# A change to a kernel

A Trainium2 kernel in Tile. Each change is traced through the code before it is run; then its result is given, and at the end why.

## The inputs

From the reference program:

~~~python
D_MODEL = 1024
BATCH = 1
SEQ = 1024
DEPTH = 1
DEC_BATCH = 8
DEC_SEQ = 4
PAST_LEN = 8192
PAGE_SIZE = 128
N_META = 16
D_FF = 2816
GLA_HEADS = 4
GLA_DK = D_MODEL // (2 * GLA_HEADS)
GLA_DV = D_MODEL // GLA_HEADS
GLA_GATE_RANK = 16
GLA_GATE_TAU = 16.0
GLA_CHUNK = 64
S5_WIDTH = D_MODEL
S5_GROUP = 16
S5_GROUPS = S5_WIDTH // S5_GROUP
S5_STATE = 64
EPS = 1e-6
IN_SPLITS = (GLA_HEADS * GLA_DK, GLA_HEADS * GLA_DK, GLA_HEADS * GLA_DV, GLA_HEADS * GLA_DV,
             GLA_GATE_RANK, S5_WIDTH, D_MODEL, D_MODEL)
IN_COLS = sum(IN_SPLITS)
kernel_name = "gla_s5_gated_hybrid_step"
F32 = jnp.float32
_first_inputs = setup_inputs
_narrow_inputs = setup_inputs
~~~

The reference program's inputs, by name, type and shape:

~~~text
x_prompt: float32 [1, 1024, 1024]
x_sample: float32 [8, 4, 1024]
state_gla: float32 [1, 8, 4, 128, 256]
state_s5_re: float32 [1, 8, 64, 64]
state_s5_im: float32 [1, 8, 64, 64]
meta_tokens: float32 [16, 1024]
norm_ffn1: float32 [1, 1024]
ffn1_w_gate: float32 [1, 1024, 2816]
ffn1_w_up: float32 [1, 1024, 2816]
ffn1_w_down: float32 [1, 2816, 1024]
norm_mix: float32 [1, 1024]
w_in: float32 [1, 1024, 6160]
gla_w_gate_up: float32 [1, 16, 512]
gla_b_gate: float32 [1, 512]
gla_norm: float32 [1, 1024]
gla_w_out: float32 [1, 1024, 1024]
s5_a_re: float32 [1, 64, 64]
s5_a_im: float32 [1, 64, 64]
s5_log_dt: float32 [1, 64]
s5_b_re: float32 [1, 64, 64, 16]
s5_b_im: float32 [1, 64, 64, 16]
s5_c_re: float32 [1, 64, 16, 64]
s5_c_im: float32 [1, 64, 16, 64]
s5_d: float32 [1, 64, 16]
s5_w_glu_a: float32 [1, 1024, 1024]
s5_w_glu_b: float32 [1, 1024, 1024]
w_out: float32 [1, 1024, 1024]
norm_ffn2: float32 [1, 1024]
ffn2_w_gate: float32 [1, 1024, 2816]
ffn2_w_up: float32 [1, 1024, 2816]
ffn2_w_down: float32 [1, 2816, 1024]
norm_final: float32 [1024]
~~~

## The kernel

This version passes the check below. Parts that the changes do not touch are left out, as marked.

~~~python
from contextlib import ExitStack
import numpy as np
import concourse.bass as bass
from concourse import mybir
from concourse.masks import make_identity
P = 128
FT, FR, I32 = mybir.dt.float32, mybir.dt.float32r, mybir.dt.int32
AF, OP = mybir.ActivationFunctionType, mybir.AluOpType
EPS = 1e-6
GATE_TAU = 16.0
QSCALE = 128 ** -0.5
MAGIC = 12582912.0
TWO_PI_HI = 6.28125
TWO_PI_LO = 0.0019353071795864769
class Ops:
    def __init__(self, nc):
        self.nc = nc
    def tt(self, out, a, b, op, eng=None):
        (eng or self.nc.vector).tensor_tensor(out=out, in0=a, in1=b, op=op)
    def mul(self, out, a, b, eng=None):
        self.tt(out, a, b, OP.mult, eng)
    def add(self, out, a, b, eng=None):
        self.tt(out, a, b, OP.add, eng)
    def sub(self, out, a, b, eng=None):
        self.tt(out, a, b, OP.subtract, eng)
    def ts(self, out, a, s1, op0, s2=None, op1=None, eng=None):
        kw = {} if op1 is None else dict(op1=op1)
        (eng or self.nc.vector).tensor_scalar(out=out, in0=a, scalar1=s1, scalar2=s2, op0=op0, **kw)
    def stt(self, out, a, s, b, op0, op1):
        self.nc.vector.scalar_tensor_tensor(out=out, in0=a, scalar=s, in1=b, op0=op0, op1=op1)
    def cmul(self, ore, oim, ar, ai, br, bi, t1, t2, engs=None):
        e1, e2 = engs or (None, None)
        self.mul(t1, ar, br, e1)
        self.mul(t2, ai, bi, e2)
        self.mul(ore, ar, bi, e1)
        self.mul(oim, ai, br, e2)
        self.add(oim, ore, oim, e2)
        self.sub(ore, t1, t2, e1)
def s5_expm1(o, T, x, pfx):
    t, k, r, p, m, s = (T(pfx + n) for n in ("t", "k", "r", "p", "m", "s"))
# ... lines 41 to 55 left out
    o.mul(m, p, s)
    return s, m
def s5_base(o, nc, T, are, aim, ldt, shape_b):
    s, m = yield from s5_expm1(o, T, ldt, "d")
    dt = T("dt")
    o.add(dt, s, m)
    dtb = dt if shape_b is None else dt.to_broadcast(shape_b)
    x, y = T("x"), T("y")
    o.mul(x, are, dtb)
# ... lines 65 to 89 left out
    for _ in range(3):
# ... lines 91 to 93 left out
        o.ts(wi, wi, 2.0, OP.mult)
        o.sub(wr, t2, t1)
    yield
    Er, Ei, cr, ci, den = (T(n) for n in ("Er", "Ei", "cr", "ci", "den"))
    o.stt(Er, er, 1.0, wr, OP.add, OP.mult)
    o.add(Er, Er, er)
# ... lines 100 to 106 left out
    o.mul(t2, Ei, aim)
    o.add(cr, t1, t2)
    o.mul(cr, cr, den)
    o.mul(t1, Ei, are)
    o.mul(t2, Er, aim)
    o.sub(ci, t1, t2)
    o.mul(ci, ci, den)
    return dict(er=er, wr=wr, wi=wi, Er=Er, Ei=Ei, cr=cr, ci=ci)
def s5_powers(o, apr, api, L, br):
    (t1, t2) = L
    n = 1
    while n < 8:
        h = min(n, 8 - n)
        o.cmul(apr[:, n + 1:n + 1 + h], api[:, n + 1:n + 1 + h],
               apr[:, 1:1 + h], api[:, 1:1 + h],
               br(apr[:, n:n + 1], h), br(api[:, n:n + 1], h), t1[:, :h], t2[:, :h])
        n += h
        yield
class S5:
    NT = 146
    def __init__(self, ctx, tc, nc, A, ps_sm, par, ident, dram):
        self.tc, self.nc, self.A, self.ps_sm = tc, nc, A, ps_sm
        self.par, self.ident, self.dram = par, ident, dram
        self.o = Ops(nc)
        self.bp = ctx.enter_context(tc.tile_pool(name="s5base", bufs=1))
        b = self.bp
        self.apr = b.tile([P, 9, 32], FT, name="apr")
        self.api = b.tile([P, 9, 32], FT, name="api")
        self.cf = [b.tile([P, 32], FT, name=f"cf{i}") for i in range(2)]
        self.r8 = b.tile([P, 32], FT, name="r8")
        self.wp = [b.tile([P, 8, 32], FT, name=f"wp{i}") for i in range(2)]
        self.delta = b.tile([P, 16], FT, name="delta")
        self.pg = b.tile([64, 129], FT, name="pg")
        nc.sync.dma_start(self.pg, A["par2"])
        self.Ad = [dram.tile([8, 64, 64], FT, name=f"Ad{i}") for i in range(2)]
        self.kd = [dram.tile([P, 8, 16], FT, name=f"kd{i}") for i in range(8)]
        self.ub = [dram.tile([P, 8, self.NT], FT, name=f"ub{i}") for i in range(8)]
        self.yb = [dram.tile([P, 8, 138], FT, name=f"yb{i}") for i in range(8)]
    def base(self):
        nc, o, par, A = self.nc, self.o, self.par, self.A
        idv = self.ident.rearrange("p (g c) -> p g c", c=16)
        o.add(self.delta, idv[:, 0], idv[:, 1])
        for g in range(2, 8):
            o.add(self.delta, self.delta, idv[:, g])
        yield
        with self.tc.tile_pool(name="s5t", bufs=1) as tp:
            T = lambda n: tp.tile([P, 32], FT, name="a" + n)
# ... lines 154 to 158 left out
            nc.gpsimd.memset(self.api[:, 0], 0.0)
            nc.vector.tensor_copy(self.cf[0], d["cr"])
            nc.vector.tensor_copy(self.cf[1], d["ci"])
            L = [tp.tile([P, 4, 32], FT, name=f"L{i}") for i in range(2)]
            yield from s5_powers(o, self.apr, self.api, L, lambda a, h: a.to_broadcast([P, h, 32]))
            yield
            o.ts(self.r8, d["er"], 1.0, OP.add)
# ... lines 166 to 172 left out
            for i in range(-3, 8):
                dst = w if i < 0 else [self.wp[0][:, i], self.wp[1][:, i]]
                if i < 0 or i > 0:
                    o.mul(t1, src[0], src[0])
                    o.mul(t2, src[1], src[1])
                    o.stt(dst[1], src[0], 2.0, src[1], OP.mult, OP.mult)
                    o.sub(dst[0], t1, t2)
                    o.mul(t1, dst[0], dst[0])
                    o.mul(t2, dst[1], dst[1])
# ... lines 182 to 190 left out
        with self.tc.tile_pool(name="s5t2", bufs=1) as tp:
            pg = self.pg
            def T2(n):
                one = n in ("dt",) or (n[0] == "d" and n != "den")
                return tp.tile([64, 1 if one else 64], FT, name="b" + n)
            d = yield from s5_base(o, nc, T2, pg[:, 0:64], pg[:, 64:128], pg[:, 128:129], [64, 64])
            pr = [tp.tile([64, 9, 64], FT, name=f"pr{i}") for i in range(2)]
            o.ts(pr[0][:, 1], d["Er"], 1.0, OP.add)
            nc.vector.tensor_copy(pr[1][:, 1], d["Ei"])
            L = [tp.tile([64, 4, 64], FT, name=f"LL{i}") for i in range(2)]
            yield from s5_powers(o, pr[0], pr[1], L, lambda a, h: a.to_broadcast([64, h, 64]))
            yield
            cp = [tp.tile([64, 8, 64], FT, name=f"cp{i}") for i in range(2)]
            crb, cib = (d[n][:, None, :].to_broadcast([64, 4, 64]) for n in ("cr", "ci"))
            nc.vector.tensor_copy(cp[0][:, 0], d["cr"])
            nc.vector.tensor_copy(cp[1][:, 0], d["ci"])
            for l in (1, 4):
                r = slice(l, l + 4)
                o.cmul(cp[0][:, r], cp[1][:, r], pr[0][:, r], pr[1][:, r], crb, cib, L[0], L[1])
                yield
            for i in range(2):
                for l in range(8):
                    nc.sync.dma_start(self.Ad[i][7 - l], cp[i][:, l])
            yield
    def open_u(self, ctx, pool):
        self.up = pool(ctx, "s5u")
        self.u_done = set()
        self.ust = [self.up.tile([P, 8, self.NT], FT, name=n, bufs=2 if n == "U" else 1) for n in ("U", "ust")]
        for t in self.ust:
            self.nc.gpsimd.memset(t[:, 4:8, 0:8], 0.0)
            self.nc.gpsimd.memset(t[:, 0:4, 138:146], 0.0)
    def open_pools(self, ctx, pool):
        self.tp = pool(ctx, "s5tab", bufs=2)
        self.wk = b = pool(ctx, "s5wk")
        nc, A = self.nc, self.A
        self.h0 = b.tile([P, 64, 8], FT, name="h0")
        self.xs = [b.tile([P, 32, 8], FT, name=f"xs{i}") for i in range(2)]
        self.fin = b.tile([P, 64], FT, name="fin")
        self.blk = [b.tile([P, 4, 32], FT, name=f"blk{i}") for i in range(2)]
# ... lines 230 to 232 left out
        self.toep = [self.wk.tile([P, 8, P], FT, name=f"toep{i}") for i in range(2)]
        for t in self.toep:
            nc.gpsimd.memset(t, 0.0)
    def put_u(self, k, t0, n, ps, last):
        nc = self.nc
        st = self.ust[min(k, 1)]
        npr = min(1024, t0 + n) - t0
        c0 = 10 + t0 // 8
        nc.scalar.activation(out=st[:, :, c0:c0 + npr // 8],
                             in_=ps[:, 0:npr].rearrange("p (n s) -> p s n", s=8), func=AF.Copy)
        if last:
            smp = ps[:, npr:npr + 32].rearrange("p (n s) -> p s n", s=4)
            nc.scalar.activation(out=st[:, 0:4, 0:8], in_=smp, func=AF.Copy)
            nc.scalar.activation(out=st[:, 4:8, 138:146], in_=smp, func=AF.Copy)
            nc.scalar.activation(out=st[:, :, 8:10],
                                 in_=ps[:, npr + 32:npr + 48].rearrange("p (n s) -> p s n", s=8), func=AF.Copy)
            nc.scalar.dma_start(self.ub[k], st)
            self.u_done.add(k)
    def load_ab(self, k):
        nc, A = self.nc, self.A
        js = slice(4 * k, 4 * k + 4)
        t = [self.wk.tile([P, 4, 130], FT, name=f"st{i}").rearrange("p j n -> p (j n)")[:, :512] for i in range(4)]
        for i in range(2):
            nc.sync.dma_start(t[i], self.Ad[i][:, 8 * k:8 * k + 8, :].rearrange("s g p -> s (g p)")[None, :, :]
                              .to_broadcast([16, 8, 512]))
            nc.sync.dma_start(t[2 + i], A[("s5bT_re", "s5bT_im")[i]][:, 512 * k:512 * k + 512][:, None, :]
                              .to_broadcast([16, 8, 512]))
        return t[0:2], t[2:4]
    def load_cb(self, k):
        nc, A = self.nc, self.A
        js = slice(4 * k, 4 * k + 4)
        self.cb = [self.tp.tile([P, 4, 16], FT, name=f"cb{i}", bufs=1) for i in range(4)]
        for c, n in zip(self.cb, ("s5c_re", "s5c_im", "s5b_re", "s5b_im")):
            nc.sync.dma_start(c, A[n][:, js])
    def tables(self, k):
        nc, o, tp = self.nc, self.o, self.tp
        js = slice(4 * k, 4 * k + 4)
        v, g = nc.vector, nc.gpsimd
        cb = self.cb
        def ct():
            return [tp.tile([P, 4, 9, 16], FT, name=f"ct{i}", bufs=1) for i in range(2)]
        ca = [tp.tile([P, 4, 9, 16], FT, name=f"ca{i}", bufs=1) for i in range(2)]
        t = ct()
        sh = [P, 4, 9, 16]
        cr, ci = (cb[i][:, :, None, :].to_broadcast(sh) for i in range(2))
        ar, ai = (x[:, :, js].rearrange("p l j -> p j l")[:, :, :, None].to_broadcast(sh) for x in (self.apr, self.api))
        o.mul(ca[1], ci, ar, g)
        o.mul(t[0], cr, ar)
        o.mul(t[1], ci, ai)
        yield
        o.sub(ca[0], t[0], t[1])
        o.mul(t[0], cr, ai)
        o.add(ca[1], ca[1], t[0])
        u = [tp.tile([P, 4, 16], FT, name=f"bu{i}", bufs=1) for i in range(4)]
        fr, fi = (self.cf[i][:, js, None].to_broadcast([P, 4, 16]) for i in range(2))
        br, bi = cb[2:]
        o.mul(u[0], fr, br)
        o.mul(u[1], fi, bi)
        o.mul(u[2], fr, bi)
        o.mul(u[3], fi, br)
        for h in range(2):
            r = slice(64 * h, 64 * h + 64)
            o.sub(self.blk[0][r, :, 16 * h:16 * h + 16], u[0][r], u[1][r])
            o.stt(self.blk[1][r, :, 16 * h:16 * h + 16], u[2][r], -1.0, u[3][r], OP.mult, OP.subtract)
        yield
# ... lines 298 to 302 left out
                                 start=(i == 0), stop=(i == 1))
        cx = tp.tile([P, 8, P], FT, name="cx")
        cxv = cx.rearrange("p (j h) x -> p h j x", h=2)
        for h in range(2):
            r = slice(64 * h, 64 * h + 64)
            src = [ca[i][r, :, 1:9].rearrange("p j l c -> p j (l c)") for i in range(2)]
            nc.scalar.activation(out=cxv[0:64, h], in_=src[0], func=AF.Copy)
            nc.scalar.activation(out=cxv[64:128, h], in_=src[1], func=AF.Copy, scale=-1.0)
        yield
        kl = tp.tile([P, 8, 16], FT, name="kl", bufs=1)
        nc.scalar.activation(out=kl.rearrange("p l c -> p (l c)"), in_=pk[:, :P], func=AF.Copy)
        o.stt(kl[:, 0], self.delta, self.par[:, 44 + k:45 + k], kl[:, 0], OP.mult, OP.add)
        nc.sync.dma_start(self.kd[k], kl)
        rot = [tp.tile([P, 4, 130], FT, name=f"rot{i}") for i in range(2)]
        v.memset(rot[0][:, :, 0:1], 1.0)
        v.memset(rot[1][:, :, 0:1], 0.0)
        q = [c.rearrange("p a b c -> p (a b c)")[:, :256].rearrange("p (j n) -> p j n", j=4) for c in ct()]
        for i in range(8):
            n = 1 << i
            m = min(n, 130 - n)
            wr, wi = (self.wp[c][:, i, js, None].to_broadcast([P, 4, m]) for c in range(2))
            e = v if i < 5 else g
            o.cmul(rot[0][:, :, n:n + m], rot[1][:, :, n:n + m], rot[0][:, :, 0:m], rot[1][:, :, 0:m], wr, wi,
                   q[0][:, :, :m], q[1][:, :, :m], engs=(e, e))
            if i == 4:
                yield
        at, bt = self.load_ab(k)
        if k < 7:
            self.load_cb(k + 1)
        yield
        bx = tp.tile([P, 8, 2, 64], FT, name="bx")
        V = lambda a: a.rearrange("p (g q) -> p g q", q=64)
        for i in range(2):
            x = [c.rearrange("p a b c -> p (a b c)")[:, :512] for c in ct()]
            o.mul(x[0], at[0], bt[i])
            o.mul(x[1], at[1], bt[1 - i])
            (o.sub, o.add)[i](bx[:, :, i, :], V(x[0]), V(x[1]))
        toep = self.toep[k % 2]
        kdv = self.kd[k].rearrange("(g c) l x -> c g (l x)", c=16)
        for s in range(8):
            nc.sync.dma_start(toep[s::8, :, 16 * s:], kdv[:, :, 0:128 - 16 * s])
        self.tab = getattr(self, "tab", {})
        self.tab[k] = (cx, bx, toep, rot)
    def loadu(self, k):
        assert k in self.u_done
        U = self.up.tile([P, 8, self.NT], FT, name="U", bufs=2)
        self.nc.sync.dma_start(U, self.ub[k].rearrange("(g c) s n -> (c s) g n", c=16))
        self.U = getattr(self, "U", {})
        self.U[k] = U
    def states(self, k):
        nc, o, wk = self.nc, self.o, self.wk
        js = slice(4 * k, 4 * k + 4)
        v, g = nc.vector, nc.gpsimd
        cx, bx, toep, rot = self.tab.pop(k)
        U = self.U.pop(k)
        X = [wk.tile([P, 4, 138], FT, name=f"X{i}") for i in range(2)]
        d0 = wk.tile([P, 4, 130], FT, name="d0")
        nc.scalar.activation(out=d0, in_=self.r8[:, js, None].to_broadcast([P, 4, 130]), func=AF.Copy)
        nc.gpsimd.memset(d0[:, :, 0:1], 0.0)
        for b in range(4):
            px = self.ps_sm()
            for h in range(2):
                nc.tensor.matmul(px[:, h * 138:h * 138 + 138], bx[:, 2 * b + h].rearrange("p i q -> p (i q)"),
                                 U[:, 2 * b + h, 8:146], start=True, stop=True)
            for h in range(2):
                for i in range(2):
                    dst, src = X[i][64 * h:64 * h + 64, b], px[64 * i:64 * i + 64, h * 138:h * 138 + 138]
                    if h == 0 or i == 0:
                        nc.scalar.activation(out=dst, in_=src, func=AF.Copy)
                    else:
                        v.tensor_copy(dst, src)
        yield
        xr, xi = X[0][:, :, 0:130], X[1][:, :, 0:130]
        for i in range(2):
            g.tensor_copy(self.xs[i][:, js], X[i][:, :, 130:138])
        t = [wk.tile([P, 4, 130], FT, name=f"st{i}") for i in range(4)]
        o.mul(t[1], rot[1], xi, g)
        o.mul(t[0], rot[0], xr)
        o.mul(t[3], rot[1], xr, g)
        o.mul(t[2], rot[0], xi)
        yield
        G, S = (t[0], t[2]), (t[1], t[3])
        o.add(G[0], t[0], t[1])
        o.sub(G[1], t[2], t[3])
        F = lambda a: a.rearrange("p j n -> p (j n)")
        for i in range(2):
            v.tensor_tensor_scan(F(S[i]), F(d0), F(G[i]), 0.0, OP.mult, OP.add)
        yield
        HT = wk.tile([P, 8, 139], FT, name="HT", bufs=2)
# ... lines 392 to 398 left out
        HV = HT.rearrange("p (j h) n -> p h j n", h=2)
        yield
        for h in range(2):
            r = slice(64 * h, 64 * h + 64)
            o.sub(HV[0:64, h, :, 9:139], z[0][r], z[1][r])
            o.add(HV[64:128, h, :, 9:139], z[2][r], z[3][r])
        g.tensor_copy(self.fin[:, 8 * k:8 * k + 8, None], HT[:, :, 138:139])
        self.out_args = (toep, cx, HT, U)
    def outputs(self, k, dst):
        nc, wk = self.nc, self.wk
        v = nc.vector
        toep, cx, HT, U = self.out_args
        yield
        ysb = wk.tile([P, 8, 138], FT, name="ysb")
# ... lines 413 to 426 left out
        yt = wk.tile([P, 8, 138], FT, name="yt")
        nc.sync.dma_start(yt, self.yb[k])
        yield
        yield
        yield
        y5 = wk.tile([P, NT2], FT, name="y5")
        nc.scalar.activation(out=y5[:, 0:1024].rearrange("p (n s) -> p s n", s=8), in_=yt[:, :, 10:138], func=AF.Gelu_apprx_tanh)
        nc.scalar.activation(out=y5[:, 1024:1056].rearrange("p (n s) -> p s n", s=4), in_=yt[:, 0:4, 0:8], func=AF.Gelu_apprx_tanh)
        nc.scalar.dma_start(dst, y5)
    def finish(self):
        nc, o = self.nc, self.o
        nc.sync.dma_start(self.A["o_s5fin"], self.fin)
        q = [self.wk.tile([P, 4, w], FT, name=n).rearrange("p j n -> p (j n)")[:, :256].rearrange("p (j b) -> p j b", b=8)
             for n, w in (("st0", 130), ("st1", 130), ("st2", 130), ("st3", 130), ("X0", 138), ("X1", 138))]
        nc.sync.dma_start(q[4], self.A["s5h0p_re"])
        nc.sync.dma_start(q[5], self.A["s5h0p_im"])
        ar, ai = (x[:, 4, :, None].to_broadcast([P, 32, 8]) for x in (self.apr, self.api))
        o.cmul(q[0], q[1], ar, ai, q[4], q[5], q[2], q[3])
        for i in range(2):
            o.add(q[i], q[i], self.xs[i])
            nc.sync.dma_start(self.A["o_s5smp"][i], q[i])
CH3 = [(0, 256), (256, 384), (640, 432)]
CH2 = [(0, 256), (256, 384), (640, 416)]
NMAX = 432
NT3, NT2 = 1072, 1056
FGROUPS = [[0, 1]] + [[4 * i + j + 2 for j in range(4)] for i in range(5)]
class Weights:
    AHEAD_SPLIT, AHEAD_LOAD = 2, 4
    def __init__(self, ctx, tc, nc, src, order):
        self.nc, self.src, self.order = nc, src, order
        self.rp = ctx.enter_context(tc.tile_pool(name="wraw", bufs=2))
        self.hp = ctx.enter_context(tc.tile_pool(name="wspl", bufs=3))
        self.nl = self.ns = 0
        self.raw, self.hl = {}, {}
    def load_to(self, n):
        while self.nl <= min(n, len(self.order) - 1):
            t = self.rp.tile([P, 1024], FT, name="wr")
            self.nc.sync.dma_start(t, self.src[self.order[self.nl]])
            self.raw[self.nl] = t
            self.nl += 1
    def split_to(self, n):
        while self.ns <= min(n, len(self.order) - 1):
            self.load_to(self.ns)
            r = self.raw.pop(self.ns)
            h = self.hp.tile([P, 1024], FR, name="wh")
            l = self.hp.tile([P, 1024], FR, name="wl")
            self.nc.scalar.activation(out=h, in_=r, func=AF.Copy)
            self.nc.vector.tensor_tensor(out=l, in0=r, in1=h.bitcast(FT), op=OP.subtract)
            self.hl[self.ns] = (h, l)
            self.ns += 1
    def get(self, i, oldest=None):
        first = i if oldest is None else oldest
        self.split_to(i)
        self.split_to(first + self.AHEAD_SPLIT)
        self.load_to(first + self.AHEAD_LOAD)
        for k in [k for k in self.hl if k < first]:
            del self.hl[k]
        return self.hl[i]
def build(ctx, tc, nc, A):
    o = Ops(nc)
    v, g, act, pe = nc.vector, nc.gpsimd, nc.scalar, nc.tensor
    E = ctx.enter_context
    def pool(ctx_, name, bufs=1, side="left"):
        return ctx_.enter_context(tc.tile_pool(name=name, bufs=bufs, side=side, reuse_waits="tile"))
    cs = pool(ctx, "const")
    dram = E(tc.tile_pool(name="scratch", bufs=1, space=bass.MemoryType.DRAM))
    ps = E(tc.tile_pool(name="psum", bufs=4, space=bass.MemoryType.PSUM))
    def ps_mm():
        return ps.tile([P, 512], FT, name="mm")
    def ps_sm():
        return ps.tile([P, 512], FT, name="sm")
    par = cs.tile([P, 148], FT, name="par")
    ident = cs.tile([P, P], FT, name="ident")
    eps = cs.tile([P, 1], FT, name="eps")
    one1 = cs.tile([P, 1], FT, name="one1")
# ... lines 502 to 504 left out
    W = Weights(ctx, tc, nc, A["wst"], A["order"])
    xa = pool(ctx, "acts")
    class Sched:
        def __init__(self):
            self.gens, self.n, self.q = [], 0, []
        def later(self, d, fn):
            self.q.append((self.n + d, fn))
        def slot(self):
            self.n += 1
            due = [f for (t, f) in self.q if t <= self.n]
            self.q = [(t, f) for (t, f) in self.q if t > self.n]
            for f in due:
                f()
            for gen in list(self.gens):
                if next(gen, "end") == "end":
                    self.gens.remove(gen)
        def flush(self):
            while self.q:
                self.slot()
        def drain(self, *gens):
            while any(x in self.gens for x in gens) if gens else self.gens:
                self.slot()
        def add(self, gen, wait=0):
            if wait:
                self.later(wait, lambda: self.gens.append(gen))
            else:
                self.gens.append(gen)
            return gen
    sch = Sched()
    def new_x(ch):
        return [tuple(xa.tile([P, 8, n], FR, name=f"x{i}{c}") for i in "hl") for c, (t0, n) in enumerate(ch)]
    def split(xh, xl, t, eng=None):
        act.activation(out=xh, in_=t, func=AF.Copy)
        (eng or v).tensor_tensor(out=xl, in0=t, in1=xh.bitcast(FT), op=OP.subtract)
    def group(ws, x, n, off=0, nk=8):
        p = ps_mm()[:, :n]
        wh, wl = ws
        for k in range(nk):
            b = slice(P * (off + k), P * (off + k + 1))
            xh, xl = x[k]
            pe.matmul(p, wh[:, b], xh, start=(k == 0), stop=False)
            pe.matmul(p, wh[:, b], xl, start=False, stop=False)
            pe.matmul(p, wl[:, b], xh, start=False, stop=(k == nk - 1))
        return p
    def xk(x, c):
        return [(x[c][0][:, k], x[c][1][:, k]) for k in range(8)]
    def tiles(jobs, ch, x, head=False, pair=False):
        jobs = list(jobs)
# ... lines 553 to 559 left out
        if pair:
            for a, b in zip(jobs[::2], jobs[1::2]):
                seq += [(j, c, a[0]) for c in cs_ for j in (a, b)]
        else:
# ... lines 564 to 568 left out
    def rsqrt(tp, src, n, scale, rows=P):
        x, y, t = (tp.tile([P, 4], FT, name=f"rq{i}", bufs=2)[:rows, :n] for i in range(3))
        s = tp.tile([P, 4], I32, name="rqs", bufs=2)[:rows, :n]
# ... lines 572 to 575 left out
        for _ in range(3):
# ... lines 577 to 579 left out
            else:
                o.mul(t, y, y)
                o.mul(t, t, x)
                o.stt(y, t, 1.5, y, OP.add, OP.mult)
        return y
    class Norm:
        def __init__(self, tp, ch, h, gcol, out=None):
            self.tp, self.ch, self.h, self.gcol, self.out = tp, ch, h, gcol, out
            self.acc, self.x, self.pend = {}, {}, None
            self.done = set()
        def add(self, c, m):
            n = self.ch[c][1]
            if c not in self.acc:
                self.acc[c] = self.tp.tile([P, NMAX], FT, name="nacc", bufs=2)[:, :n]
                act.activation(out=self.acc[c], in_=self.h[c][:, m], func=AF.Square)
            else:
                self.lag()
                q = self.tp.tile([P, NMAX], FT, name="nsq", bufs=2)[:, :n]
                act.activation(out=q, in_=self.h[c][:, m], func=AF.Square)
                self.pend = (self.acc[c], q)
        def lag(self):
            if self.pend is not None:
                o.add(self.pend[0], self.pend[0], self.pend[1])
                self.pend = None
        def sums(self, c):
            self.lag()
            n = self.ch[c][1]
            self.cuts = [min(j, n - P) for j in range(0, n, P)]
            p = ps_sm()
            for j, q in enumerate(self.cuts):
                pe.matmul(p[:, j:j + 1], self.acc[c][:, q:q + P], one1, start=True, stop=True)
            self.rs = rsqrt(self.tp, p[:, 0:len(self.cuts)], len(self.cuts), 1.0 / 1024)
        def apply(self, c):
            t0, n = self.ch[c]
            r = ps_sm()[:, :n]
            for j, q in enumerate(self.cuts):
                pe.matmul(r[:, q:q + P], self.rs[:, j:j + 1].to_broadcast([P, P]), ident, start=True, stop=True)
            if self.out is None:
                self.x[c] = tuple(xa.tile([P, 8, n], FR, name=f"x{i}{c}") for i in "hl")
            for k in range(8):
                t = self.tp.tile([P, NMAX], FT, name="at", bufs=3)[:, :n]
# ... lines 621 to 626 left out
        def fin(self, c, d=None):
            if d is None:
                self.sums(c)
                self.apply(c)
            else:
                sch.later(d, lambda: self.sums(c))
                sch.later(d + 1, lambda: self.apply(c))
        def get(self, c):
            while c not in self.done:
                sch.slot()
            return self.x
    def ffn(i, ch, h, xget, tp, nxt, corder):
        cs_ = range(len(ch))
        for gi, fs in enumerate(FGROUPS):
# ... lines 641 to 643 left out
            def ev_gate(c, t0, n, p, f):
                sg[c, f] = tp.tile([P, NMAX], FT, name="sg", bufs=4)
                act.activation(out=sg[c, f][:, :n], in_=p, func=AF.Silu)
            def ev_up(c, t0, n, p, f):
                t = tp.tile([P, NMAX], FT, name="at", bufs=3)[:, :n]
                o.mul(t, p, sg.pop((c, f))[:, :n])
                ah[c, f] = tp.tile([P, n], FR, name=f"ah{c}{fs.index(f)}")
                al[c, f] = tp.tile([P, n], FR, name=f"al{c}{fs.index(f)}")
                split(ah[c, f], al[c, f], t)
            jobs = []
            for f in fs:
                jobs.append((i, lambda c, t0, n, p, f=f: ev_gate(c, t0, n, p, f)))
                jobs.append((i + 1, lambda c, t0, n, p, f=f: ev_up(c, t0, n, p, f)))
                i += 2
            tiles(jobs, ch, xget, head=gi == 0)
            last = gi == len(FGROUPS) - 1
            def down(c, m, i):
                n = ch[c][1]
                p = group(W.get(i + m // nm), [(ah[c, f], al[c, f]) for f in fs], n,
                          off=(m % nm) * kf, nk=kf)
                o.stt(h[c][:, m], p, 0.5, h[c][:, m], OP.mult, OP.add)
# ... lines 665 to 669 left out
            else:
# ... lines 671 to 675 left out
                i += 8 // nm
                for c, d in zip(corder, (1, 3)):
                    nxt.fin(c, d)
                for m in range(8):
# ... lines 680 to 683 left out
            i += 8 // nm
        return i
    hsp = dram.tile([P, 8, NT2], FT, name="h_spill")
    s5ctx = ctx.enter_context(ExitStack())
    c1 = ExitStack()
    hp = pool(c1, "h1", side="right")
    tp = pool(c1, "f1", side="right")
    h = [hp.tile([P, 8, n], FT, name=f"h{c}") for c, (t0, n) in enumerate(CH3)]
# ... lines 692 to 701 left out
    for c in range(3):
# ... lines 703 to 707 left out
        else:
            if c == 1:
                W.split_to(1)
            n1.fin(c, 2 * c - 1)
    s5 = S5(s5ctx, tc, nc, A, ps_sm, par, ident, dram)
    sch.add(s5.base(), wait=12)
    n2 = Norm(tp, CH3, h, 8)
    wi = ffn(0, CH3, h, n1.get, tp, n2, (0, 1, 2))
    s5.open_u(s5ctx, pool)
    for c, (t0, n) in enumerate(CH2):
        nc.sync.dma_start(hsp[:, :, t0:t0 + n], h[c][:, :, :n])
    u_jobs = [(wi + k, lambda c, t0, n, p, k=k: s5.put_u(k, t0, n, p, c == 2)) for k in range(8)]
    tiles(u_jobs[:2], CH3, n2.get, head=True)
    c1.close()
    ga = dram.tile([8, P, NT2], FT, name="gate_a")
    gb = dram.tile([8, P, NT2], FT, name="gate_b")
    y5d = dram.tile([8, P, NT2], FT, name="y5")
    c1 = ExitStack()
    tp = pool(c1, "p2")
# ... lines 727 to 751 left out
    def ev_gate(c, t0, n, p, dst, m):
        t = tp.tile([P, NMAX], FT, name="gt", bufs=2)[:, :n]
        act.activation(out=t, in_=p, func=AF.Sigmoid)
        nc.scalar.dma_start(dst[m, :, t0:t0 + n], t)
    x2 = [n2.x[c] for c in range(3)]
    xg = [(a[:, :, :n], b[:, :, :n]) for (a, b), (t0, n) in zip(x2, CH2)]
    tiles([(wi + 8 * q + m, lambda c, t0, n, p, d=d, m=m: ev_gate(c, t0, n, p, d, m))
           for q, d in enumerate((gb, ga)) for m in range(8)], CH2, lambda c: xg)
    wi += 16
    sch.drain()
# ... lines 762 to 764 left out
    ogd = dram.tile([8, P, NT2], FT, name="og")
    tpool = pool(ctx, "tmp")
    tmp = lambda name: tpool.tile([P, NMAX], FT, name=name, bufs=2)
    cg = ExitStack()
    gp = pool(cg, "glr", side="right")
    glr = gp.tile([P, NT3], FT, name="glr")
    gup = gp.tile([P, 512], FT, name="gup")
    with ExitStack() as c1:
        tp = pool(c1, "glw", side="right")
        for q in range(8):
            nc.sync.dma_start(gup[16 * q:16 * q + 16], A["gate_up"])
        glw = tp.tile([P, 8, 16], FT, name="glw")
        nc.sync.dma_start(glw, A["w_glr"])
        gl2 = tp.tile([P, 8, P], FR, name="gl2")
        wv = gl2.rearrange("p k (r i m) -> p k r i m", r=4, i=2)
        src = glw[:, :, None, :].to_broadcast([P, 8, 4, 16])
        act.activation(out=wv[:, :, :, 0], in_=src, func=AF.Copy)
        o.sub(wv[:, :, :, 1], src, wv[:, :, :, 0].bitcast(FT))
# ... lines 783 to 789 left out
    tp = pool(cg, "gla", side="right")
    t_ = lambda sh, name, dt=FT, bufs=1: tp.tile(sh, dt, name=name, bufs=bufs)
# ... lines 792 to 804 left out
    bt = t_([P, 8], "btmp")
# ... lines 806 to 814 left out
    PT = [t_([P, P], f"PT{i}") for i in range(2)]
# ... lines 816 to 821 left out
    def blocks(t):
        return (t[:, 0:1024].rearrange("p (i t) -> p i t", t=P), t[:, 1024:1056].rearrange("p (i t) -> p i t", t=4))
    def prep(hd, D):
        B = t_([P, NT3], "B")
        G = t_([P, NT3], "G")
# ... lines 827 to 853 left out
        G = t_([P, NT3], "G")
        Gp, Gs = blocks(G)
        o.sub(Gp, Bp, Bp[:, :, 63:64].to_broadcast([P, 8, P]))
        v.tensor_copy(G[:, 1024:], B[:, 1024:])
        yield
# ... lines 859 to 861 left out
        G = t_([P, NT3], "G")
        Gp, Gs = blocks(G)
        o.sub(Gp, Bp[:, :, 127:128].to_broadcast([P, 8, P]), Bp)
        o.sub(Gs, Bs[:, :, 3:4].to_broadcast([P, 8, 4]), Bs)
        o.sub(G[:, 1056:1072], B[:, 1071:1072].to_broadcast([P, 16]), B[:, 1056:1072])
        yield
        act.activation(out=Es[3], in_=G, func=AF.Exp, scale=sc)
        D.update(E=Es, dec=dec)
    def win(i):
        t = P * i if i < 8 else NT3 - P
        c = max(c for c in range(3) if CH3[c][0] <= t)
        return c, t - CH3[c][0], t
    def gla(hd, D):
        qc, kc, qi, kd = D["E"]
        dec, vt = D["dec"], D["v"]
        Sb = t_([P, 8, 256], "Sb")
        nc.sync.dma_start(Sb, A["state_gla"][hd])
        st = {}
        def A_(i):
            c, q, t = win(i)
            r = slice(t, t + P)
            p = ps_sm()
            pe.matmul(p[:, 0:P], kc[:, r], qc[:, r], start=True, stop=True)
# ... lines 885 to 892 left out
            act.activation(out=kt, in_=p[:, P:2 * P], func=AF.Copy)
            st["pt", i], st["kt", i] = pt, kt
        def norm_rows(p, rows):
            sq = t_([P, 256], "sq")
            ss = t_([P, 1], "ss", bufs=2)
            act.activation(out=sq[:rows], in_=p, func=AF.Square, accum_out=ss[:rows])
            rs = rsqrt(tp, ss[:rows], 1, 1.0 / 256, rows)
            on = t_([P, 256], "on", bufs=2)
            act.activation(out=on[:rows], in_=p, func=AF.Copy, scale=rs)
            return on
        def B_(i):
            c, q, t = win(i)
            p = ps_sm()
            S = st["S"]
            pe.matmul(p[:, 256:512], st["kt", i], vt[:, i], start=True, stop=True)
            S2 = t_([P, 256], "S", bufs=2)
            o.stt(S2, S, dec[:, i:i + 1], p[:, 256:512], OP.mult, OP.add)
            p2 = ps_sm()
            pe.matmul(p2[:, 0:256], st["pt", i], vt[:, i], start=True, stop=False)
            pe.matmul(p2[:, 0:256], qi[:, t:t + P], S, start=False, stop=True)
            st["S"] = S2
            st["on", i] = norm_rows(p2[:, 0:256], P)
            if i == 7:
                nc.sync.dma_start(A["o_glap"][hd], S2)
        def C_(i):
            on = st.pop(("on", i))
            n = P if i < 8 else 32
            t = P * i
            sr = D["sr"]
            p = ps_sm()
            for e in range(2):
                pe.transpose(p[:, e * n:e * n + n], on[:n, P * e:P * e + P], ident[:n, :n])
            f = t_([P, 2, P], "ogf", bufs=2)[:, :, :n]
            for e in range(2):
                o.stt(f[:, e], p[:, e * n:e * n + n], par[:, 16 + 2 * hd + e:17 + 2 * hd + e], sr[:, e, t:t + n], OP.mult, OP.mult)
            nc.sync.dma_start(ogd[2 * hd:2 * hd + 2, :, t:t + n].rearrange("e p t -> p e t"), f)
# ... lines 929 to 931 left out
        yield
        kt8, pt8 = st["kt", 8], st["pt", 8]
        km = t_([P, P], "km", bufs=2)
        o.ts(km, kt8, bm[:, 4:5], OP.mult)
        p = ps_sm()
        pe.matmul(p[:, 0:256], km, vt[:, 8], start=True, stop=True)
        S = t_([P, 256], "S", bufs=2)
        v.tensor_copy(S, p[:, 0:256])
        st["S"] = S
        A_(0)
        yield
# ... lines 943 to 951 left out
        for r in range(2):
            for j in range(4):
                q = slice(32 * j, 32 * j + 32)
                pe.matmul(p[q, 0:256], qim[:, 4 * r + j], Sb[:, 4 * r + j], start=(r == 0), stop=(r == 1 and j > 0))
        pe.matmul(p[0:32, 0:256], pt8, vt[:, 8], start=False, stop=True)
# ... lines 957 to 960 left out
        yield
        st["on", 8] = norm_rows(os_, 32)
        for b in range(4):
            km = t_([P, P], "km", bufs=2)
            o.ts(km, kt8, bm[:, b:b + 1], OP.mult)
            pp = [ps_sm()[:, 0:256] for _ in range(2)]
            for i in range(2):
                r = slice(64 + 32 * i, 96 + 32 * i)
                pe.matmul(pp[i], km[r], vt[r, 8], start=True, stop=True)
            for i in range(2):
# ... lines 971 to 976 left out
    def window(hd, wi, prev):
        D = {}
# ... lines 979 to 982 left out
        for i in range(9):
            c, q, t = win(i)
            p = ps_mm()[:, :256]
            for k in range(8):
                b = slice(256 * (k % 4), 256 * (k % 4) + 256)
                wh, wl = (u[:, b] for u in w[k // 4])
                xh, xl = (u[:, k, q:q + P] for u in x2[c])
# ... lines 990 to 999 left out
        def ev_k(c, t0, n, p):
            for e in (kc, kd):
                o.mul(e[:, t0:t0 + n], p, e[:, t0:t0 + n])
        def ev_q(c, t0, n, p):
            for e in (qc, qi):
                o.stt(e[:, t0:t0 + n], p, QSCALE, e[:, t0:t0 + n], OP.mult, OP.mult)
        tiles([(wi + 2, ev_k), (wi + 3, ev_q)], CH3, lambda c: x2)
        if prev is not None:
            sch.drain(prev)
# ... lines 1009 to 1011 left out
        def ev_r(c, t0, n, p, e):
            t = tmp("ta")[:, :n]
            act.activation(out=t, in_=p, func=AF.Sigmoid)
            o.mul(sr[:, e, t0:t0 + n], p, t)
        tiles([(wi + 4 + e, lambda c, t0, n, p, e=e: ev_r(c, t0, n, p, e)) for e in range(2)], CH2, lambda c: xg,
              pair=hd == 3)
        return wi + 6, gen
    gen = None
    for hd in range(4):
        wi, gen = window(hd, wi, gen)
    s5d = dram.tile([8, P, NT2], FT, name="s5o")
# ... lines 1023 to 1034 left out
    def load_z(j):
        if j < len(seq):
            m, c = seq[j]
            t0, n = CH2[c]
            zb[m, c] = tmp("tb")[:, :n]
            nc.sync.dma_start(zb[m, c], gb[m, :, t0:t0 + n])
    def ev_b(c, t0, n, p, m):
        t = tmp("ta")[:, :n]
        act.activation(out=t, in_=p, func=AF.Sigmoid)
        o.mul(t, t, zb.pop((m, c)))
        load_z(3 * m + c + 2)
        sgb[m, c] = t
    def ev_a(c, t0, n, p, m):
        t = sgb.pop((m, c))
        o.mul(t, p, t)
        nc.sync.dma_start(s5d[m, :, t0:t0 + n], t)
    def glu(ms):
        tiles([(wi + 2 * m + e, lambda c, t0, n, p, m=m, ev=ev: ev(c, t0, n, p, m))
               for m in ms for e, ev in enumerate((ev_b, ev_a))], CH2, lambda c: y5, pair=True)
    load_z(0)
    load_z(1)
# ... lines 1056 to 1060 left out
    h = [h2.tile([P, 8, CH2[c][1]], FT, name=f"g{c}") for c in range(2)]
    cm_ = ExitStack()
    mp = pool(cm_, "mrg", side="right")
    og = [tuple(mp.tile([P, 8, n], FR, name=f"o{i}{c}") for i in "hl") for c, (t0, n) in enumerate(CH2)]
    def load_og():
        st = []
        for c, (t0, n) in enumerate(CH2):
            for k0 in range(0, 8, 2):
                s = mp.tile([P, 2, NMAX], FT, name="ogs", bufs=3)[:, :, :n]
                nc.sync.dma_start(s, ogd[k0:k0 + 2, :, t0:t0 + n].rearrange("k p t -> p k t"))
                st.append((c, k0, s))
                if len(st) > 2:
                    c_, k_, s_ = st.pop(0)
                    for k in range(2):
                        split(og[c_][0][:, k_ + k], og[c_][1][:, k_ + k], s_[:, k])
                yield
        for c_, k_, s_ in st:
            for k in range(2):
                split(og[c_][0][:, k_ + k], og[c_][1][:, k_ + k], s_[:, k])
# ... lines 1080 to 1090 left out
    def load_m(j):
        if j < len(seq):
            m, c = seq[j]
            t0, n = CH2[c]
            a, b = tmp("ta")[:, :n], tmp("tb")[:, :n]
            nc.sync.dma_start(a, ga[m, :, t0:t0 + n])
            nc.sync.dma_start(b, s5d[m, :, t0:t0 + n])
            ld[m, c] = (a, b)
    def ev_m(c, t0, n, p, m):
        a, b = ld.pop((m, c))
        t = mp.tile([P, NMAX], FT, name="mt", bufs=2)[:, :n]
        o.mul(t, p, a)
        o.add(t, t, b)
        load_m(3 * m + c + 2)
        split(mg[c][0][:, m], mg[c][1][:, m], t)
    load_m(0)
    load_m(1)
    tiles([(wi + m, lambda c, t0, n, p, m=m: ev_m(c, t0, n, p, m)) for m in range(8)], CH2, lambda c: og)
    wi += 8
    cm_.close()
    tp = pool(ch2, "f2", side="right")
    h.append(tp.tile([P, 8, CH2[2][1]], FT, name="g2"))
    nc.sync.dma_start(h[2], hsp[:, :, CH2[2][0]:])
    n3 = Norm(tp, CH2, h, 24)
    def w_out(m, c, j):
        p = group(W.get(j), xk(mg, c), CH2[c][1])
        o.add(h[c][:, m], p, h[c][:, m])
        n3.add(c, m)
        sch.slot()
# ... lines 1120 to 1132 left out
    ch2.close()
def _pair(x):
    r = x.shape[2:]
    y = x.reshape((32, 2, 64) + r).transpose((1, 2, 0) + tuple(range(3, 3 + len(r))))
    return np.ascontiguousarray(y.reshape((128, 32) + r))
def _mtiles(w):
    n = w.shape[1] // P
    return w.reshape(8, P, n, P).transpose(2, 1, 0, 3).reshape(n, P, 1024)
def _ffn_tiles(wg, wu, wd):
    g, u = _mtiles(wg), _mtiles(wu)
    d = wd.reshape(22, P, 8, P)
    out = []
    for fs in FGROUPS:
        for f in fs:
            out += [g[f], u[f]]
        nm = 8 // len(fs)
        for m in range(0, 8, nm):
            out.append(d[fs[0]:fs[-1] + 1, :, m:m + nm].transpose(1, 2, 0, 3).reshape(P, 1024))
    return out
def _arrays(x):
    x = {k: np.asarray(v) for k, v in x.items()}
    one = {k: v[0] for k, v in x.items()}
    w_in = one["w_in"]
    q, k, v, r, gl, u, ga, gb = np.split(w_in, np.cumsum([512, 512, 1024, 1024, 16, 1024, 1024]), axis=1)
    t = _ffn_tiles(one["ffn1_w_gate"], one["ffn1_w_up"], one["ffn1_w_down"])
    n1 = len(t)
    t += list(_mtiles(u)) + list(_mtiles(gb)) + list(_mtiles(ga))
    vt = v.reshape(2, 4, P, 4, 256).transpose(3, 0, 2, 1, 4).reshape(4, 2, P, 1024)
    kt, qt, rt = _mtiles(k), _mtiles(q), _mtiles(r)
    for h in range(4):
        t += [vt[h, 0], vt[h, 1], kt[h], qt[h], rt[2 * h], rt[2 * h + 1]]
    at, bt = _mtiles(one["s5_w_glu_a"]), _mtiles(one["s5_w_glu_b"])
    for m in range(8):
        t += [bt[m], at[m]]
    t += list(_mtiles(one["gla_w_out"])) + list(_mtiles(one["w_out"]))
    n_o = len(t)
    t += _ffn_tiles(one["ffn2_w_gate"], one["ffn2_w_up"], one["ffn2_w_down"])
    n_f = n_o + n1
    order = (list(range(n1)) + list(range(n1 - 4, n_o)) + list(range(n_o - 8, n_o))
             + list(range(n_o, n_f)) + list(range(n_f - 4, n_f)))
    tok = np.concatenate([x["x_prompt"][0], x["x_sample"].reshape(32, 1024), x["meta_tokens"]], 0)
    fm = lambda a: a.reshape(8, P).T
    par = np.concatenate([
        fm(one["norm_ffn1"]), fm(one["norm_mix"]), fm(one["gla_norm"]), fm(one["norm_ffn2"]), fm(x["norm_final"]),
        one["gla_b_gate"].reshape(4, P).T, fm(one["s5_d"].reshape(-1)),
        _pair(one["s5_a_re"]), _pair(one["s5_a_im"]), _pair(np.repeat(one["s5_log_dt"][:, None], 64, 1))], 1)
    sr, si = one["state_s5_re"], one["state_s5_im"]
    arrays = dict(
        wst=np.stack(t), xT=tok.T.reshape(8, P, NT3).transpose(1, 0, 2), par=par,
        par2=np.concatenate([one["s5_a_re"], one["s5_a_im"], one["s5_log_dt"][:, None]], 1),
        w_glr=gl.reshape(8, P, 16).transpose(1, 0, 2), gate_up=one["gla_w_gate_up"],
        state_gla=one["state_gla"].transpose(1, 2, 0, 3),
        s5c_re=_pair(one["s5_c_re"].transpose(0, 2, 1)), s5c_im=_pair(one["s5_c_im"].transpose(0, 2, 1)),
        s5b_re=_pair(one["s5_b_re"]), s5b_im=_pair(one["s5_b_im"]),
        s5bT_re=one["s5_b_re"].transpose(2, 0, 1).reshape(16, 4096),
        s5bT_im=one["s5_b_im"].transpose(2, 0, 1).reshape(16, 4096),
        s5h0=np.concatenate([sr.transpose(2, 1, 0), si.transpose(2, 1, 0)], 0),
        s5h0p_re=_pair(sr.transpose(1, 2, 0)), s5h0p_im=_pair(si.transpose(1, 2, 0)))
    return {k: np.ascontiguousarray(a) for k, a in arrays.items()}, order
_OUTS = dict(o_y=(P, 8, NT2), o_s5fin=(P, 64), o_s5smp=(2, P, 32, 8), o_glap=(4, P, 256), o_glas=(4, P, 8, 256))
def _results(o):
    y = o["o_y"].transpose(2, 1, 0).reshape(NT2, 1024)
    f = o["o_s5fin"]
    s = o["o_s5smp"].reshape(2, 2, 64, 32, 8).transpose(0, 4, 3, 1, 2).reshape(2, 1, 8, 64, 64)
    return (y[None, :1024], y[1024:].reshape(8, 4, 1024), o["o_glap"][None, None],
            f[:64].T[None, None], f[64:].T[None, None],
            o["o_glas"].transpose(2, 0, 1, 3)[None], s[0], s[1])
def kernel(**inputs):
# ... lines 1201 to 1205 left out
    arrays, A = {}, {"order": order}
    for name, a in ins.items():
        arrays[name] = a
        A[name] = nc.dram_tensor(name, a.shape, mybir.dt.from_np(a.dtype), kind="ExternalInput").ap()
    for name, shape in _OUTS.items():
        A[name] = nc.dram_tensor(name, shape, FT, kind="ExternalOutput").ap()
# ... lines 1212 to 1214 left out
    r = _run(nc, [arrays], core_ids=[0])
    return tuple(np.ascontiguousarray(a) for a in _results(r.results[0]))
~~~

## The check

Each version is built for the chip and then run in the instruction-level simulator with its race detector on. The run must end, and the outputs must be finite and agree with the reference within bounds. A version can fail by a data race, a semaphore race, a deadlock, NaN or inf, wrong values, a read of memory that it has not written, or a refusal by the build. The simulator fills memory that was never written with NaN and refuses most reads of bytes that still belong to an earlier tile. Tile gives a tile its slot at its first write; tiles of one tag take their slots in the order in which the code first writes them, while other ready work may be reordered; a deadlock over slots is found when the kernel is built.

## Change 1, to the kernel above

~~~diff
--- before.py
+++ after.py
@@ -138,7 +138,7 @@
         self.delta = b.tile([P, 16], FT, name="delta")
         self.pg = b.tile([64, 129], FT, name="pg")
         nc.sync.dma_start(self.pg, A["par2"])
-        self.Ad = [dram.tile([8, 64, 64], FT, name=f"Ad{i}") for i in range(2)]
+        self.Ad = dram.tile([8, 64, 2, 64], FT, name="Ad")
         self.kd = [dram.tile([P, 8, 16], FT, name=f"kd{i}") for i in range(8)]
         self.ub = [dram.tile([P, 8, self.NT], FT, name=f"ub{i}") for i in range(8)]
         self.yb = [dram.tile([P, 8, 138], FT, name=f"yb{i}") for i in range(8)]
@@ -210,7 +210,7 @@
                 yield
             for i in range(2):
                 for l in range(8):
-                    nc.sync.dma_start(self.Ad[i][7 - l], cp[i][:, l])
+                    nc.sync.dma_start(self.Ad[7 - l, :, i], cp[i][:, l])
             yield
     def open_u(self, ctx, pool):
         self.up = pool(ctx, "s5u")
@@ -249,21 +249,14 @@
             nc.scalar.dma_start(self.ub[k], st)
             self.u_done.add(k)
     def load_ab(self, k):
-        nc, A = self.nc, self.A
-        js = slice(4 * k, 4 * k + 4)
-        t = [self.wk.tile([P, 4, 130], FT, name=f"st{i}").rearrange("p j n -> p (j n)")[:, :512] for i in range(4)]
-        for i in range(2):
-            nc.sync.dma_start(t[i], self.Ad[i][:, 8 * k:8 * k + 8, :].rearrange("s g p -> s (g p)")[None, :, :]
-                              .to_broadcast([16, 8, 512]))
-            nc.sync.dma_start(t[2 + i], A[("s5bT_re", "s5bT_im")[i]][:, 512 * k:512 * k + 512][:, None, :]
-                              .to_broadcast([16, 8, 512]))
-        return t[0:2], t[2:4]
+        nc = self.nc
+        a, b = (self.wk.tile([P, 1040], FT, name=n)[:, :1024] for n in ("sa", "sb"))
+        nc.sync.dma_start(a, self.Ad[:, 8 * k:8 * k + 8].rearrange("s g i q -> s (g i q)")[None, :, :].to_broadcast([16, 8, 1024]))
+        nc.sync.dma_start(b, self.A["s5bT"][:, 1024 * k:1024 * k + 1024][:, None, :].to_broadcast([16, 8, 1024]))
+        return tuple(x.rearrange("p (g i q) -> p g i q", i=2, q=64) for x in (a, b))
     def load_cb(self, k):
-        nc, A = self.nc, self.A
-        js = slice(4 * k, 4 * k + 4)
-        self.cb = [self.tp.tile([P, 4, 16], FT, name=f"cb{i}", bufs=1) for i in range(4)]
-        for c, n in zip(self.cb, ("s5c_re", "s5c_im", "s5b_re", "s5b_im")):
-            nc.sync.dma_start(c, A[n][:, js])
+        self.cb = self.tp.tile([P, 4, 4, 16], FT, name="cb", bufs=1)
+        self.nc.sync.dma_start(self.cb, self.A["s5cb"][:, 4 * k:4 * k + 4])
     def tables(self, k):
         nc, o, tp = self.nc, self.o, self.tp
         js = slice(4 * k, 4 * k + 4)
@@ -274,7 +267,7 @@
         ca = [tp.tile([P, 4, 9, 16], FT, name=f"ca{i}", bufs=1) for i in range(2)]
         t = ct()
         sh = [P, 4, 9, 16]
-        cr, ci = (cb[i][:, :, None, :].to_broadcast(sh) for i in range(2))
+        cr, ci = (cb[:, :, i, None, :].to_broadcast(sh) for i in range(2))
         ar, ai = (x[:, :, js].rearrange("p l j -> p j l")[:, :, :, None].to_broadcast(sh) for x in (self.apr, self.api))
         o.mul(ca[1], ci, ar, g)
         o.mul(t[0], cr, ar)
@@ -285,7 +278,7 @@
         o.add(ca[1], ca[1], t[0])
         u = [tp.tile([P, 4, 16], FT, name=f"bu{i}", bufs=1) for i in range(4)]
         fr, fi = (self.cf[i][:, js, None].to_broadcast([P, 4, 16]) for i in range(2))
-        br, bi = cb[2:]
+        br, bi = cb[:, :, 2], cb[:, :, 3]
         o.mul(u[0], fr, br)
         o.mul(u[1], fi, bi)
         o.mul(u[2], fr, bi)
@@ -309,6 +302,7 @@
             nc.scalar.activation(out=cxv[0:64, h], in_=src[0], func=AF.Copy)
             nc.scalar.activation(out=cxv[64:128, h], in_=src[1], func=AF.Copy, scale=-1.0)
         yield
+        at, bt = self.load_ab(k)
         kl = tp.tile([P, 8, 16], FT, name="kl", bufs=1)
         nc.scalar.activation(out=kl.rearrange("p l c -> p (l c)"), in_=pk[:, :P], func=AF.Copy)
         o.stt(kl[:, 0], self.delta, self.par[:, 44 + k:45 + k], kl[:, 0], OP.mult, OP.add)
@@ -326,17 +320,16 @@
                    q[0][:, :, :m], q[1][:, :, :m], engs=(e, e))
             if i == 4:
                 yield
-        at, bt = self.load_ab(k)
         if k < 7:
             self.load_cb(k + 1)
         yield
         bx = tp.tile([P, 8, 2, 64], FT, name="bx")
-        V = lambda a: a.rearrange("p (g q) -> p g q", q=64)
         for i in range(2):
-            x = [c.rearrange("p a b c -> p (a b c)")[:, :512] for c in ct()]
-            o.mul(x[0], at[0], bt[i])
-            o.mul(x[1], at[1], bt[1 - i])
-            (o.sub, o.add)[i](bx[:, :, i, :], V(x[0]), V(x[1]))
+            x = [self.wk.tile([P, 4, 138], FT, name=f"X{c}").rearrange("p j n -> p (j n)")[:, :512]
+                 .rearrange("p (g q) -> p g q", q=64) for c in range(2)]
+            o.mul(x[0], at[:, :, 0], bt[:, :, i])
+            o.mul(x[1], at[:, :, 1], bt[:, :, 1 - i])
+            (o.sub, o.add)[i](bx[:, :, i], x[0], x[1])
         toep = self.toep[k % 2]
         kdv = self.kd[k].rearrange("(g c) l x -> c g (l x)", c=16)
         for s in range(8):
@@ -375,7 +368,8 @@
         xr, xi = X[0][:, :, 0:130], X[1][:, :, 0:130]
         for i in range(2):
             g.tensor_copy(self.xs[i][:, js], X[i][:, :, 130:138])
-        t = [wk.tile([P, 4, 130], FT, name=f"st{i}") for i in range(4)]
+        t = [a[:, i].rearrange("p (j n) -> p j n", j=4) for n in ("sa", "sb")
+             for a in [wk.tile([P, 1040], FT, name=n).rearrange("p (i x) -> p i x", i=2)] for i in range(2)]
         o.mul(t[1], rot[1], xi, g)
         o.mul(t[0], rot[0], xr)
         o.mul(t[3], rot[1], xr, g)
@@ -436,8 +430,8 @@
     def finish(self):
         nc, o = self.nc, self.o
         nc.sync.dma_start(self.A["o_s5fin"], self.fin)
-        q = [self.wk.tile([P, 4, w], FT, name=n).rearrange("p j n -> p (j n)")[:, :256].rearrange("p (j b) -> p j b", b=8)
-             for n, w in (("st0", 130), ("st1", 130), ("st2", 130), ("st3", 130), ("X0", 138), ("X1", 138))]
+        q = [a[:, 256 * i:256 * i + 256].rearrange("p (j b) -> p j b", b=8) for n in ("sa", "sb")
+             for a in [self.wk.tile([P, 1040], FT, name=n)] for i in range(3)]
         nc.sync.dma_start(q[4], self.A["s5h0p_re"])
         nc.sync.dma_start(q[5], self.A["s5h0p_im"])
         ar, ai = (x[:, 4, :, None].to_broadcast([P, 32, 8]) for x in (self.apr, self.api))
@@ -1182,10 +1176,9 @@
         par2=np.concatenate([one["s5_a_re"], one["s5_a_im"], one["s5_log_dt"][:, None]], 1),
         w_glr=gl.reshape(8, P, 16).transpose(1, 0, 2), gate_up=one["gla_w_gate_up"],
         state_gla=one["state_gla"].transpose(1, 2, 0, 3),
-        s5c_re=_pair(one["s5_c_re"].transpose(0, 2, 1)), s5c_im=_pair(one["s5_c_im"].transpose(0, 2, 1)),
-        s5b_re=_pair(one["s5_b_re"]), s5b_im=_pair(one["s5_b_im"]),
-        s5bT_re=one["s5_b_re"].transpose(2, 0, 1).reshape(16, 4096),
-        s5bT_im=one["s5_b_im"].transpose(2, 0, 1).reshape(16, 4096),
+        s5cb=np.stack([_pair(a) for a in (one["s5_c_re"].transpose(0, 2, 1), one["s5_c_im"].transpose(0, 2, 1),
+                                          one["s5_b_re"], one["s5_b_im"])], 2),
+        s5bT=np.stack([one["s5_b_re"], one["s5_b_im"]], 1).transpose(3, 0, 1, 2).reshape(16, 8192),
         s5h0=np.concatenate([sr.transpose(2, 1, 0), si.transpose(2, 1, 0)], 0),
         s5h0p_re=_pair(sr.transpose(1, 2, 0)), s5h0p_im=_pair(si.transpose(1, 2, 0)))
     return {k: np.ascontiguousarray(a) for k, a in arrays.items()}, order
~~~

### Trace

1. The hunks in order:
   - `Ad` becomes one DRAM tile `[8, 64, 2, 64]`, and the base writes go to `Ad[7 - l, :, i]`.
   - `load_ab` fills two tiles, tags `sa` and `sb`, `[P, 1040]`, in place of `st0..st3`, with two DMAs instead of four.
   - `load_cb` makes one tile `cb` `[P, 4, 4, 16]` from a new input `s5cb`, and the readers index it.
   - `load_ab(k)` moves up, ahead of `kl` and `rot`.
   - The `bx` scratch moves from the `ct` tags to `X0`/`X1`.
   - `states` takes its four `t` views from `sa`/`sb`, and `finish` takes its six `q` views from them.
   - The host arrays are merged into `s5cb` and `s5bT`.

2. `Ad` write. Source `cp[i][:, l]` is `[64, 64]` over (g, q). Destination `Ad[7 - l, :, i]` is also `[64, 64]`, with row step 128 elements. For l=0 it fills s=7, and for l=7 it fills s=0. With i=0,1 all 16 slices cover 8·64·2·64 elements once. Every byte has a writer.

3. `Ad` read. `Ad[:, 8k:8k+8]` flattens to `[8, 1024]`, because 8 groups × 2 × 64 are contiguous. k=0 reads groups 0..7, k=3 reads 24..31 and k=7 reads 56..63, inside 64. The broadcast is `[16, 8, 1024]`, so partition c·8+s gets row s. The destination is `[:, :1024]` of 1040, with 128 partitions in its leading dim. One DRAM tile now carries both halves, and Tile tracks the accesses to it. The Trainium skill page "DMA: Bandwidth & Descriptors" says that a DMA reading what an earlier DMA wrote must wait for its completion semaphore, and that the shared sync queue gives no such order. Here the named DRAM tile gives Tile the dependency, from which it generates the wait.

4. `s5bT`. `np.stack([re, im], 1)` on `[64, 64, 16]` gives `[64, 2, 64, 16]`. `transpose(3, 0, 1, 2)` gives `[16, 64, 2, 64]`, which reshapes to `[16, 8192]`. Block k at 1024k begins at group 8k; k=7 ends at 8192. The layout inside is (g, i, q), the same as that of `a`. Partition c·8+s gets channel c. Consistent.

5. `s5cb`. Each `_pair` result is `[128, 32, 16]`. Stacking on axis 2 gives `[128, 32, 4, 16]`. Rows 4k..4k+3 make `[P, 4, 4, 16]`, k=7 ending at 32. Index order is c_re, c_im, b_re, b_im; `cr, ci` take 0 and 1, and `br, bi` take 2 and 3. `cb[:, :, i, None, :]` is `[P, 4, 1, 16]`, broadcast to `[P, 4, 9, 16]`. `load_cb(k + 1)` comes after all readers of `cb` in `tables(k)`, and the single slot is released by those readers. The left-out kernel lines that form `ins` are not shown, but the printed loop over `ins.items()` declares whatever names it holds.

6. `bx` arithmetic. `at[:, :, 0]` and `bt[:, :, i]` are `[P, 8, 64]`. `x` is 512 of the 552 elements of an `X` tile, viewed `[P, 8, 64]`. For i=0: a_re·b_re − a_im·b_im. For i=1: a_re·b_im + a_im·b_re. Both match the removed lines. Both scratch tiles are fully written over the 512 elements read. All operands are SBUF operands on the vector engine, starting at partition 0.

7. `states` views. `sa` viewed `(i x)` with i=2 gives halves of 520 = 4·130. So t[0], t[1] lie in `sa`, and t[2], t[3] in `sb`, without overlap. The comprehension makes one tile per name, since `for a in [wk.tile(...)]` runs once per n. `F(S[i])` flattens contiguous 520-element runs. The gpsimd multiply into t[1] and the vector multiply into t[0] touch disjoint bytes of one tile; later readers are tracked by Tile. No unwritten element is read: each half gets its full 520.

8. `finish` views. Slices 0..255, 256..511 and 512..767 of 1040 in each tile give q[0..2] in `sa` and q[3..5] in `sb`. The two input DMAs fill q[4] and q[5]. `cmul` writes q[0..3] before reading each. In bounds, and its outputs and scratch do not alias its inputs.

9. Space: `st0..3` held 4·2080 = 8320 bytes, and `sa`+`sb` hold 2·4160 = 8320. `cb` was 4·256 = 1024 and remains 1024. There is no printed growth. Whether a left-out line still takes an `st` tag cannot be seen.

10. Does the earlier `load_ab` make a slot cycle? `sa`, `sb`, `X0`, `X1` have one slot each. Within one `tables(k)`: `at` is written, two yields pass, then `bx` needs both `at` and an `X` slot. Within `states`: X is written, a yield, then `t` needs the `sa` slot while X is live. If these two ran in the same slots with the code order X(states), `at`, `t`, X(bx), then `t` would wait for `at` to be released. That release would need `bx`, `bx` would need X, and X would wait for the `t` multiplies. That would be a true cycle.

11. Is that order produced? It needs `tables` of one k to be interleaved with the first phases of `states` of another. The driver is `s5_chain`, which is left out. If it runs them one after another, as with `tables(1)` then `states(0)`, the order is `at`, X(bx) twice, bx done, then X(states), `t`. With `states(0)` before `tables(1)`, `t` and X are released by the `HV` writes or earlier. Both serial orders close: the last reader of each tag comes before the next tile's first write. Interleaving with `outputs` alone takes only `ysb`, `yt` and `y5` in printed lines. The reverse cycle (`t` before `at`, X(bx) before X(states)) is impossible, because each generator orders its own pair. The question stays open only on an unseen line.

12. The moved DMAs' neighbours: on sync, `load_ab` now precedes the `kd[k]` store. If `sa` is still held, the load waits, but the release of `sa` does not depend on `kd[k]` in printed code: `bx` and the `t` readers need no `toep`. `toep` is read by the outputs for its k, after the store. No cycle there.

13. Weighing: layouts, shapes, writers and space all agree. The riskiest access is the X-tag scratch in `bx` while `at` holds `sa`; it is closed for serial generators by `bx` finishing in the same stretch of code that takes X. Only an interleaving of `tables` with `states` could deadlock the build, and no printed line shows one. The forecast is that the version passes.

Verdict before the run: it passes the check (chance of passing: 77 in 100).

### Result

The version passed the check.

## Why change 1 passed

A near version was refused by the build:

~~~text
ValueError: Not enough space for pool "s5wk" with 57.15625 kb per partition, max_allocated=0 in MemoryType.SB. There was 49.78125 kb per partition left
  Pool allocated at kernel.py:484
  line 1205, in kernel: with _tile.TileContext(nc) as tc, ExitStack() as ctx:
~~~

From that version to this one:

~~~diff
--- before.py
+++ after.py
@@ -251,9 +251,8 @@
     def load_ab(self, k):
         nc = self.nc
-        a, b = (self.wk.tile([P, 8, 2, 64], FT, name=n) for n in ("at", "bt"))
-        f = lambda x: x.rearrange("p g i q -> p (g i q)")
-        nc.sync.dma_start(f(a), self.Ad[:, 8 * k:8 * k + 8].rearrange("s g i q -> s (g i q)")[None, :, :].to_broadcast([16, 8, 1024]))
-        nc.sync.dma_start(f(b), self.A["s5bT"][:, 1024 * k:1024 * k + 1024][:, None, :].to_broadcast([16, 8, 1024]))
-        return a, b
+        a, b = (self.wk.tile([P, 1040], FT, name=n)[:, :1024] for n in ("sa", "sb"))
+        nc.sync.dma_start(a, self.Ad[:, 8 * k:8 * k + 8].rearrange("s g i q -> s (g i q)")[None, :, :].to_broadcast([16, 8, 1024]))
+        nc.sync.dma_start(b, self.A["s5bT"][:, 1024 * k:1024 * k + 1024][:, None, :].to_broadcast([16, 8, 1024]))
+        return tuple(x.rearrange("p (g i q) -> p g i q", i=2, q=64) for x in (a, b))
     def load_cb(self, k):
         self.cb = self.tp.tile([P, 4, 4, 16], FT, name="cb", bufs=1)
@@ -370,5 +369,6 @@
         for i in range(2):
             g.tensor_copy(self.xs[i][:, js], X[i][:, :, 130:138])
-        t = [wk.tile([P, 4, 130], FT, name=f"st{i}") for i in range(4)]
+        t = [a[:, i].rearrange("p (j n) -> p j n", j=4) for n in ("sa", "sb")
+             for a in [wk.tile([P, 1040], FT, name=n).rearrange("p (i x) -> p i x", i=2)] for i in range(2)]
         o.mul(t[1], rot[1], xi, g)
         o.mul(t[0], rot[0], xr)
@@ -431,6 +431,6 @@
         nc, o = self.nc, self.o
         nc.sync.dma_start(self.A["o_s5fin"], self.fin)
-        q = [self.wk.tile([P, 4, w], FT, name=n).rearrange("p j n -> p (j n)")[:, :256].rearrange("p (j b) -> p j b", b=8)
-             for n, w in (("st0", 130), ("st1", 130), ("st2", 130), ("st3", 130), ("X0", 138), ("X1", 138))]
+        q = [a[:, 256 * i:256 * i + 256].rearrange("p (j b) -> p j b", b=8) for n in ("sa", "sb")
+             for a in [self.wk.tile([P, 1040], FT, name=n)] for i in range(3)]
         nc.sync.dma_start(q[4], self.A["s5h0p_re"])
         nc.sync.dma_start(q[5], self.A["s5h0p_im"])
~~~

The tightest place is SBUF space in pool `s5wk`. The near version kept `st0` to `st3` (four tiles of 2080 bytes, 8320 in all) and added `at` and `bt`, each `[P, 8, 2, 64]`, 4096 bytes, 8192 in all. Its message asks for 57.15625 KiB where 49.78125 were left, 7.375 KiB short.

This version drops those 8 KiB. `load_ab` and `states` both take the tags `sa` and `sb`, `[P, 1040]`, 4160 bytes each, 8320 in all, the size of the old four. The request becomes 49.15625 KiB, which leaves 0.625 KiB, or 640 bytes.

`finish` had to leave the `st` names as well, since any `st` tag kept there would again be added to the pool.

The views are right: halves of 520 hold `[4, 130]`, `[:, :1024]` holds (g, i, q), and `finish` ends at 768 of 1040.

The load and the scan scratch shared their slots before the change too, through `st0` to `st3`. What is new is that the `bx` scratch takes `X0` and `X1` while `sa` and `sb` are held, which could close a slot cycle. The build found none. The order in which `tables` and `states` run lies in left-out lines.

On a chip. No chip run of this version is shown, and a pass in the simulator leaves that open.

The trace in hindsight. The forecast was right. Step 9 decided it by equal sizes: 8320 bytes of `st` against 8320 of `sa` and `sb`. It did not find how close the pool stood to its limit; the near version's message gives 640 bytes of slack. Step 11 rested on the unseen `s5_chain`, and its release of `t` and X by the `HV` writes passes through left-out lines of `states`. Step 5 rested on left-out lines of `kernel`. The pass settles step 9's doubt about a remaining `st` tag of the old size, which would not fit in 640 bytes, and step 10's doubt of a slot cycle in the order built.

To carry over. When several small DMA loads are merged into larger tiles in a nearly full pool, add up the bytes of every tag that is added and every tag that is still named anywhere, then check that two uses now sharing a slot release it in the order in which they take it.
